# A change to a kernel

A Trainium2 kernel in raw Bass. Each change is traced through the code before it is run; then its result is given, and at the end why.

## The inputs

From the reference program:

~~~python
D_MODEL = 1024
BATCH = 1
SEQ = 256
DEPTH = 1
GRID_W = 64
CTX_LEN = 256
EPS = 1e-6
RET_HEADS = 4
RET_QK_DIM = 128
RET_V_DIM = 256
RET_QK_WIDTH = RET_HEADS * RET_QK_DIM
RET_V_WIDTH = RET_HEADS * RET_V_DIM
RET_CHUNK = 128
ROPE_BASE = 10000.0
HY_WIDTH = 512
HY_SHORT = 3
HY_POS_DIM = 33
HY_BANDS = (HY_POS_DIM - 1) // 2
HY_FFN = 64
HY_DECAY_TARGET = 1e-2
HY_FAST_PCT = 0.3
HY_SLOW_PCT = 1.5
N_GROUPS = 4
EXPERTS_PER_GROUP = 8
N_EXPERTS = N_GROUPS * EXPERTS_PER_GROUP
TOP_K = 2
EXPERT_HIDDEN = 512
MOE_BLOCK = 128
IN_WIDTH = 2 * RET_QK_WIDTH + 2 * RET_V_WIDTH + 3 * HY_WIDTH + 2 * D_MODEL
IN_SPLITS = (RET_QK_WIDTH, 2 * RET_QK_WIDTH, 2 * RET_QK_WIDTH + RET_V_WIDTH, 2 * RET_QK_WIDTH + 2 * RET_V_WIDTH, 2 * RET_QK_WIDTH + 2 * RET_V_WIDTH + 3 * HY_WIDTH, 2 * RET_QK_WIDTH + 2 * RET_V_WIDTH + 3 * HY_WIDTH + D_MODEL)
DEPTH_2 = 2
GROUP_W = D_MODEL // N_GROUPS
HEAD_DIM = 64
N_HEADS = GROUP_W // HEAD_DIM
NA_WIN_ROWS = 8
NA_WIN_COLS = 16
def setup_inputs(seed=0):
    out = dict(first_inputs(seed))
    for name, value in second_inputs(seed + 1).items():
        if name != "x":
            out[name + "_2"] = value
    return out
def setup_inputs(seed=0):
    import zlib
    import numpy as np
    out = dict(_drawn_inputs(seed))
    spreads = {}
    factors = {'norm1_g': 3.118,
     'norm2_g': 2.702,
     'b_in': 4.908,
     'hy_conv_b': 6.227,
     'hy_ffn_b1': 8.0,
     'hy_ffn_freq': 7.681,
     'hy_ffn_b2': 8.0,
     'router_group_b': 8.0,
     'router_expert_b': 7.102,
     'norm1_g_2': 8.0,
     'norm2_g_2': 4.669,
     'na_rpb_2': 59.807,
     'sgu_ln_g_2': 8.0,
     'sgu_ln_b_2': 8.0,
     'sgu_b_2': 8.0,
     'diff_lq1_2': 8.0,
     'diff_lk1_2': 8.0,
     'diff_lq2_2': 8.0,
     'diff_lk2_2': 8.0,
     'diff_subln_g_2': 64.0,
     'final_g_2': 9.064}
    for name, (base, spread) in spreads.items():
        noise = np.random.default_rng([zlib.crc32(name.encode()), seed]).standard_normal(out[name].shape)
        drawn = base * np.exp(spread * noise) if base else spread * noise
        out[name] = jnp.asarray(drawn.astype(out[name].dtype))
    for name, factor in factors.items():
        out[name] = (out[name] * factor).astype(out[name].dtype)
    return out
~~~

## The kernel

This version passes the check below. Parts that the changes do not touch are left out, as marked.

~~~python
from contextlib import ExitStack, contextmanager
import math
import numpy as np
import concourse.bass as bass
from concourse import mybir
F32 = mybir.dt.float32
ALU = mybir.AluOpType
ACT = mybir.ActivationFunctionType
AX_X = mybir.AxisListType.X
P = 128
D = 1024
DT = D // P
# ... lines 13 to 16 left out
HEADS = 4
# ... lines 18 to 34 left out
LAYERS = 2
GW = 256
# ... lines 37 to 39 left out
D_FF = 4 * D
FT = D_FF // P
# ... lines 42 to 55 left out
def offsets(table):
    out, at = {}, 0
# ... lines 58 to 61 left out
def build(nc, a, out):
    ctx = ExitStack()
    with ctx:
        def sem(name):
            return ctx.enter_context(nc.semaphore(name))
        def sb(name, shape, scope=ctx):
            return scope.enter_context(nc.sbuf_tensor(name, shape, F32))
        bank = [ctx.enter_context(nc.psum_tensor(f"bank{i}", [P, 512], F32)) for i in range(8)]
# ... lines 70 to 75 left out
        def plan(name, views):
            first = len(chunks)
            chunks.extend(views)
            at[name] = (first, len(views))
        at = {}
        def plan_both(name, views, beside, after):
            at[name], at[name + "_beside"] = [], []
            rest = list(beside)
            for i, v in enumerate(views):
                at[name].append(len(chunks))
                chunks.append(v)
                for _ in range(after[i]):
                    at[name + "_beside"].append(len(chunks))
                    chunks.append(rest.pop(0))
            assert not rest
        ADA0 = 4
        PAIRS = FT // 2
        LATE_CHUNKS = range(5, 12)
        ROW_CHUNKS = [(1, j) for j in range(4)] + [(0, j) for j in range(3)] + [(None, j) for j in range(8)]
        def features_first(name, j):
            return a[name][j].rearrange("p (i k) -> p i k", k=D)
# ... lines 97 to 156 left out
        plan("ada2_tail", [wide("ada_w_2", 4, 1)])
        for l in range(LAYERS):
            in_chunk.append({})
            for _, section in IN_ORDER[l]:
                if section not in in_chunk[l]:
# ... lines 162 to 171 stand in the diff
            if c in in_tmp:
                slot_of.append(None)
                load_no.append(None)
# ... lines 175 to 188 left out
        freed = {}
        settled = set()
        issued = [0]
        def chunk_tile(c, cols):
            n = chunks[c].shape[1] * chunks[c].shape[2]
            if c in in_tmp:
                return tmp[:, in_tmp[c]:in_tmp[c] + 4, :].rearrange("p a c -> p (a c)").rearrange("p (k n) -> p k n", n=cols)
            return ring[:, slot_of[c] * SLOT:slot_of[c] * SLOT + n].rearrange("p (k n) -> p k n", n=cols)
        def wait_chunk(pe, c):
            if c in in_tmp:
                pe.wait_ge(S("tmp_loaded"), 32)
                return
            pe.wait_ge(slot_loaded[slot_of[c]], 16 * load_no[c])
        def load_ahead(sp, last, upto=None):
            while issued[0] < (len(chunks) if upto is None else upto):
                c = issued[0]
                if c in in_tmp:
                    sp.wait_ge(S("moe_gather"), 1)
                    sp.dma_start(chunk_tile(c, chunks[c].shape[2]), chunks[c]).then_inc(S("tmp_loaded"), 16)
                    issued[0] += 1
                    continue
                if before_it[c] and before_it[c][-1] > last:
                    break
                for b in before_it[c]:
                    if b not in settled:
                        sp.wait_ge(*freed[b])
                sp.dma_start(chunk_tile(c, chunks[c].shape[2]), chunks[c]).then_inc(slot_loaded[slot_of[c]], 16)
                issued[0] += 1
# ... lines 217 to 221 left out
        def S(name):
            if name not in sems:
                if spare:
                    sems[name] = spare.pop()
                else:
                    sems[name] = sem(f"signal{made[0]}")
                    made[0] += 1
                counts[name] = 0
            return sems[name]
# ... lines 231 to 251 left out
        def all_of(eng, *instructions, order="dve_order"):
            for ins in instructions:
                ins.then_inc(sems[order], 1)
                counts[order] += 1
            eng.wait_ge(sems[order], counts[order])
# ... lines 257 to 265 left out
        cT = sb("cT", [P, DT, T])
        hT = sb("hT", [P, DT, 2 * T])
        tmp = sb("tmp", [P, DT, 2 * T])
# ... lines 269 to 273 left out
        mods = [sb(f"mod{i}", [P, 48, 2]) for i in range(1 + LAYERS)]
# ... lines 275 to 283 left out
        def col(name, i=0, n=1):
            return cols[:, col_at[name][0] + i:col_at[name][0] + i + n]
        class Modulations:
# ... lines 287 to 293 left out
            def pe(self, pe, c, turns=True):
                chunk, _, pair = self.jobs[c]
                wait_chunk(pe, chunk)
# ... lines 297 to 303 left out
                mm.then_inc(S(self.chunk), 1)
# ... lines 305 to 315 left out
            def act(self, act, c):
                act.wait_ge(S(self.chunk), c + 1)
                if c >= self.depth:
                    act.wait_ge(S(self.turns), c - self.depth + 1)
                nc.scalar.copy(self.part[c % self.depth][:, 0:P], self.sum_bank(c)[:, 0:P]).then_inc(S(self.parted), 1)
# ... lines 321 to 333 left out
        def add_ada_bias(mod, lo, hi, bias, n=2):
            return nc.vector.tensor_tensor(mod[:, lo:hi, 0:n], mod[:, lo:hi, 0:n],
                                           bias.rearrange("p (i a) -> p i a", a=1).to_broadcast([P, hi - lo, n]), ALU.add)
# ... lines 337 to 347 left out
        xs, cs = slice(0, T), slice(T, 2 * T)
        with ExitStack() as b1:
# ... lines 350 to 372 left out
            with ExitStack() as br:
# ... lines 374 to 377 left out
                with ExitStack() as qkv:
# ... lines 379 to 449 left out
                    def weigh(dve, s):
                        n, i, m = row_steps[s]
                        chunk, mod, first, conds = row_jobs[n]
                        if i == m == 0:
                            wait_chunk(dve, chunk)
# ... lines 455 to 481 left out
                    with stage() as block:
# ... lines 483 to 485 left out
                        def _(pe):
# ... lines 487 to 496 left out
                            pe.matmul(bank[6][:, 0:T], ones[:, :], hT[:, 0, xs], start=True, stop=True).then_inc(S("x_sum"), 1)
# ... lines 498 to 552 left out
                        def _(sp):
# ... lines 554 to 561 left out
                            sp.dma_start(cT[:, :, :], a["ctxT"]).then_inc(S("ctx_loaded"), 16)
# ... lines 563 to 614 left out
                                all_of(dve, *[nc.vector.tensor_scalar(D_of(h), two_tiles(E1("after")), log_g[:, h:h + 1], None,
                                                                      ALU.mult) for h in range(HEADS)])
# ... lines 617 to 779 left out
                    with stage() as block:
                        @block.tensor
                        def _(pe):
# ... lines 783 to 856 left out
                            wait_chunk(pe, at["hy_o"][0])
# ... lines 858 to 885 left out
                            for i in range(DT):
# ... lines 887 to 896 left out
                                mm.then_inc(S("out_tile"), 1)
                                if i % 4 == 3:
                                    freed[c] = (S("out_tile"), i + 1)
# ... lines 900 to 912 left out
                        def _(sp):
                            load_ahead(sp, at["ret_o"][0], min(in_tmp))
                            sp.wait_ge(S("mix_tile"), MIX)
                            sp.dma_start(cT[:, :, :], a["ctx2T"]).then_inc(S("ctx_loaded"), 16)
                            load_ahead(sp, at["ada2_router"][0], min(in_tmp))
                        @block.vector
                        def _(dve):
                            do = in_turn(dve, "dve_order")
                            tt, stt = nc.vector.tensor_tensor, nc.vector.scalar_tensor_tensor
                            def add_out(i):
                                dve.wait_ge(S("out_tile"), i + 1)
                                stt(out=xT[:, i, :], in0=bank[i % 4][:, 0:T], scalar=mods[0][:, 16 + i, 0:1], in1=xT[:, i, :],
                                    op0=ALU.mult, op1=ALU.add).then_inc(S("out_added"), 1)
                            def add_square(n):
# ... lines 927 to 929 left out
                                tt(tmp[:, n, cs], tmp[:, n - 1, cs], tmp[:, n, cs], ALU.add).then_inc(S("x_sq_added"), 1)
# ... lines 931 to 965 left out
                            tt(ZR, ZR, cross, ALU.subtract).then_inc(S("y_spec"), 1)
# ... lines 967 to 1025 left out
                        def _(act):
# ... lines 1027 to 1033 left out
                            for t in range(TT):
                                act.wait_ge(S("z_turned"), t + 1)
                                nc.scalar.copy(zt[:, t, :], bank[4 + t][:, :]).then_inc(S("zt_ready"), 1)
                            ada.act(act, 0)
                            for n in range(2 * HEADS):
# ... lines 1039 to 1041 left out
                                nc.scalar.copy(ST[:, n, :], bank[4 + n % 2][:, 0:VD]).then_inc(S("state_out"), 1)
                            ada.act(act, 1)
                            for n in range(4):
                                act.wait_ge(S("z_spec"), n + 1)
                                nc.scalar.copy((ZR, ZR, ZS, ZS)[n][:, n % 2, :], bank[n][:, :]).then_inc(S("z_spec_out"), 1)
# ... lines 1047 to 1054 left out
                            for h in range(HEADS):
# ... lines 1056 to 1059 left out
                                nc.scalar.copy(src, bank[h][:, :].rearrange("p (a t) -> p a t", a=2)).then_inc(S("ret_out"), 1)
# ... lines 1061 to 1073 left out
                            for i in range(4):
                                act.wait_ge(S("out_added"), i + 1)
                                nc.scalar.activation(tmp[:, i, cs], xT[:, i, :], ACT.Square).then_inc(S("x_sq"), 1)
# ... lines 1077 to 1090 left out
        with ExitStack() as b2:
# ... lines 1092 to 1138 left out
            PAIR_END = [1, 3, 7, 11]
# ... lines 1140 to 1165 left out
            def unit(u):
                if u < 4:
                    return ("na", *divmod(u, 2))
                pair, n = divmod(u - 4, 4)
# ... lines 1170 to 1257 left out
            def ctx_act(act, g, i):
                if g < CTX_IN + 4:
# ... lines 1260 to 1286 left out
                    if g == 2 and i == 1:
                        act.wait_ge(K("var"), 1)
                        nc.scalar.activation(lnst_c[:, :, 1:2], lnst_c[:, :, 1:2], ACT.Sqrt, bias=eps[:, 0:1],
                                             scale=1.0 / GW).then_inc(K("std"), 1)
                    if g == 2 and i == 3:
                        for j in range(2):
                            act.wait_ge(K("cdft"), j + 1)
                            nc.scalar.copy(yT_c[:, j, :], bank[4 + j][:, 0:T]).then_inc(K("four"), 1)
                elif 0 <= 4 * g + i - CTX_OUT < DT:
                    n = 4 * g + i - CTX_OUT
                    act.wait_ge(K("evac_v"), n + 1)
                    nc.scalar.activation(sq_c[:, n, :], cT[:, n, :], ACT.Square).then_inc(K("n2_sq"), 1)
                elif 0 <= ff_step(g, i) < 32:
                    n = ff_step(g, i)
                    act.wait_ge(K("tile"), FF1_TILE + n + 1)
                    nc.scalar.activation(ff_c(n), ctx_bank(FF1_TILE + n)[:, 0:T], ACT.Relu).then_inc(K("evac_s"), 1)
                elif ff_step(g, i) >= 32 and ff_step(g, i) % 4 == 3:
                    n = (ff_step(g, i) - 32) // 4
                    act.wait_ge(K("evac_v"), DT + n + 1)
                    nc.scalar.activation(hT[:, n, cs], cT[:, n, :], ACT.Square).then_inc(K("n2_sq"), 1)
                elif g == KV_GROUP:
                    act.wait_ge(K("tile"), KV_TILE + i + 1)
                    nc.scalar.copy((nak_1, nav_1)[i // 2][:, i % 2, :], ctx_bank(KV_TILE + i)[:, 0:T]).then_inc(K("evac_s"), 1)
# ... lines 1310 to 1366 left out
            def attend_pe(pe, s):
# ... lines 1368 to 1383 left out
                if s - 3 in PAIR_END:
                    pair = PAIR_END.index(s - 3)
                    v = nav if pair < 2 else dfv
                    pe.wait_ge(K("pt"), s - 2)
                    if pair >= 1:
                        pe.wait_ge(K("y"), pair)
# ... lines 1390 to 1428 left out
            def attend_act(act, s):
# ... lines 1430 to 1437 left out
                if s - 3 in PAIR_END:
                    pair = PAIR_END.index(s - 3)
                    act.wait_ge(K("o"), pair + 1)
# ... lines 1441 to 1468 left out
            def ctx_act_beside(act, g, n):
# ... lines 1470 to 1479 left out
                if (g, n) in NORM_AT:
                    act.wait_ge(K("n2_sum"), NORM_AT.index((g, n)) + 1)
# ... lines 1482 to 1516 left out
            with ExitStack() as s:
# ... lines 1518 to 1559 left out
                with stage() as block:
# ... lines 1561 to 1744 left out
                    def _(sp):
                        sp.dma_start(rows2[:, :], a["rows2"].to_broadcast([P, n_rows2])).then_inc(K("tables"), 16)
                        sp.dma_start(c2[:, :], a["const2"]).then_inc(K("tables"), 16)
                        for h in range(2):
                            sp.dma_start(sgu_b[h * HD:(h + 1) * HD, :, :, :],
                                         a["sgu_b"][h:h + 1].to_broadcast([HD, LAYERS, 2, P])).then_inc(K("tables"), 16)
# ... lines 1751 to 1753 left out
                    def _(act):
                        def rows(q):
                            act.wait_ge(S("moe_gather"), 2 * q + 1)
                            nc.scalar.copy(rowsT[:, 0:4, :], four(side[0])).then_inc(S("moe_rows"), 1)
# ... lines 1758 to 1763 left out
                        nc.scalar.copy(logits, bank[0][0:GROUPS + EXPERTS, 0:T]).then_inc(S("logits_out"), 1)
# ... lines 1765 to 1780 left out
                        with if_over(act):
                            with act.Fori(0, QUADS) as q:
                                with act.Fori(0, QUAD) as x:
                                    with act.Fori(0, HT) as h:
# ... lines 1785 to 1793 left out
                                        nc.scalar.copy(wrow, bank[4][:, 0:T]).then_inc(S("over_act"), 1)
                                        nc.scalar.activation(silu, bank[5][:, 0:T], ACT.Silu).then_inc(S("over_act"), 1)
                        rows(0)
                        for q in range(QUADS + 1):
                            for i in ctx_steps(3 * q):
# ... lines 1799 to 1802 left out
                                if q == QUADS and i < 2:
                                    for k in range(4 * i, 4 * i + 4):
                                        act.wait_ge(S("moe_added"), DT * (QUADS - 1) + k + 1)
                                        nc.scalar.activation(squares[:, k, :], xT[:, k, :], ACT.Square).then_inc(S("x_sq"), 1)
# ... lines 1807 to 1817 left out
                            for i in range(4):
                                ctx_act(act, 3 * q + 2, i)
                                if i == 0:
                                    act.wait_ge(S("moe_turn"), q + 1)
                                    nc.scalar.copy(hidT, four(up[0])).then_inc(S("moe_hidT"), 1)
# ... lines 1823 to 1827 left out
                            nc.scalar.copy(yb[:, 0:512], up[1][:, :]).then_inc(S("moe_y"), 1)
# ... lines 1829 to 2005 left out
            second = b2.enter_context(ExitStack())
            W = sb("second_work", [P, FT, T], second)
            biases = sb("biases", [P, 2 * HEADS, T], second)
            stat_x = sb("stat_x", [P, 2, 3, 2], second)
            lnst = sb("lnst", [P, TT, 2], second)
            gl = sb("gl", [P, LAYERS], second)
            prob_x = [W[:, 4 * i:4 * i + 4, :].rearrange("p (m a) t -> p m (a t)", m=2) for i in range(2)]
            probT_x = W[:, 8:16, :].rearrange("p (m j) t -> p m j t", m=2)
            naq, dfq, aT, su, sv, lnsq = [W[:, i:i + 2, :] for i in range(16, 28, 2)]
            dsq = W[:, 28:30, :]
            yT = tmp[:, 0:4, :].rearrange("p a (b t) -> p (a b) t", t=T)
            spec = tmp[:, 4:6, :]
# ... lines 2018 to 2026 stand in the diff
            DONE_TILES = 2
            ROPE_AT = [TILES[l].index(("x", 8, 0)) for l in range(LAYERS)]
            ATTEND_AT = [TILES[l].index(("x", 8, 1)) + 1 for l in range(LAYERS)]
            GELU_AT = [TILES[l].index(("x", 4, 1)) for l in range(LAYERS)]
# ... lines 2031 to 2039 left out
            PAIR_END_X = [3, 7, 9, 11]
            PAIR_Y = (6, 7, 2, 3)
            def unit_x(u):
                if u >= DF_UNITS:
                    return ("na", *divmod(u - DF_UNITS, 2))
                pair, n = divmod(u, 4)
# ... lines 2046 to 2059 left out
            SEVEN = ("11", "S2T2", "S3T3", "22T4", "12", "S1T1", "S4B22")
            SEVEN_BANK = {"11": 3, "12": 4, "S2T2": 5, "S3T3": 6, "22T4": 7, "S1T1": 2, "S4B22": 0}
            LAST_PAIRS = (PAIRS - 2, PAIRS - 1)
            STEPS_FF2 = PAIRS - 2
            SUMS = 8
            DONES = 8
            ADDS = 9
            two = lambda x: x.rearrange("p (c t) -> p c t", t=T)
            sum_space = [[two(tmp[:, i, :]) for i in range(3)] + [tmp[:, 3, i * P:(i + 1) * P] for i in range(3)],
                         [two(tmp[:, 4 + i, :]) for i in range(3)] + [tmp[:, 7, i * P:(i + 1) * P] for i in range(3)],
# ... lines 2070 to 2075 stand in the diff
                return bank[0 if norm % 2 else 3][:, 0:T]
            def turned_bank(i):
                return bank[(3, 5, 6, 7)[i // 2]][:, (i % 2) * T:(i % 2 + 1) * T]
# ... lines 2079 to 2085 stand in the diff
                A11, A12, S3, A22 = hidden(j)
                B11, T3, B21, B22 = weights(l, j)
                return {"11": (A11, B11), "12": (A12, B21), "S2T2": (S2, T2), "S3T3": (S3, T3), "22T4": (A22, T4),
                        "S1T1": (S1, T1), "S4B22": (S4, B22)}
            def store(sp):
                for h in range(2):
                    sp.wait_ge(S("final_unit"), 4 * (h + 1))
                    sp.dma_start(out[:, 4 * h:4 * h + 4, :], hT[:, 4 * h:4 * h + 4, 0:T]).then_inc(S("stored"), 16)
# ... lines 2094 to 2100 stand in the diff
                        stream, section, h = TILES[l][n]
                        c = in_chunk[l][section]
                        where = [i for i, t in enumerate(TILES[l]) if t[1] == section]
# ... lines 2104 to 2109 left out
                        w = chunk_tile(c, GW)
# ... lines 2111 to 2124 left out
                    def attend(l, s):
                        if s < UNITS:
# ... lines 2127 to 2129 left out
                            if s == DF_UNITS:
                                pe.wait_ge(S("in_out"), IN_BEFORE[l] + TILES[l].index(("x", 2, 1)) + 1)
# ... lines 2132 to 2146 left out
                        if s - 3 in PAIR_END_X:
                            pair = PAIR_END_X.index(s - 3)
                            v = dfv if pair < 2 else nav
                            pe.wait_ge(S("pt"), TURNS * l + turned(s - 3))
                            if pair >= 1:
                                pe.wait_ge(S("y"), 4 * l + pair)
                            if pair == 0:
                                pe.wait_ge(S("in_out"), IN_BEFORE[l] + TILES[l].index(("x", 8, 1)) + 1)
                                if l == 1:
                                    pe.wait_ge(S("in_out"), IN_BEFORE[l] + TILES[l].index(("c", 8, 1)) + 1)
                            if pair == 2:
                                pe.wait_ge(S("in_out"), IN_BEFORE[l] + TILES[l].index(("x", 3, 1)) + 1)
# ... lines 2159 to 2211 left out
                    def sum_of_squares(norm):
# ... lines 2213 to 2218 left out
                        mm.then_inc(S("norm_sum"), 1)
                    def out_products(l):
# ... lines 2221 to 2227 left out
                        def ended(mm, n):
                            mm.then_inc(S("out_tile"), 1)
                            if n % 2 == 1:
                                freed[f[n // 2]] = (S("out_tile"), DT * l + n + 1)
# ... lines 2232 to 2251 left out
                    def product(l, j, name, halves=(0, 1)):
                        a_side, b_side = operands(l, j)[name]
                        if name == SEVEN[-1]:
                            for h in halves:
                                mm = pe.matmul(bank[h][:, 0:T], a_side, b_side[:, h * T:(h + 1) * T], start=j == 0,
                                               stop=j == PAIRS - 1)
                            return mm
                        return pe.matmul(bank[SEVEN_BANK[name]][:, :], a_side, b_side, start=j == 0, stop=j == PAIRS - 1)
                    def turn(l, c, added, first, tokens, which=range(4)):
                        pe.wait_ge(S("ff2_added"), ADDS * l + added)
# ... lines 2262 to 2274 stand in the diff
                            for k in range(DT):
                                if n == 0:
                                    pe.wait_ge(S("raw"), DT * l + k + 1)
                                if n == RAW_TILES:
                                    pe.wait_ge(S("h"), 16 * l + k + 1)
                                if n < RAW_TILES:
                                    mm = pe.matmul(bank[n][:, 0:T + 1], w[:, k, (n % 2) * P:(n % 2 + 1) * P], x_raw[:, k, :],
                                                   start=k == 0, stop=k == DT - 1)
                                else:
                                    mm = pe.matmul(ff_bank(n), w[:, k, (n % 2) * P:(n % 2 + 1) * P], hT[:, k, xs],
                                                   start=k == 0, stop=k == DT - 1)
                                if n == 0 and k == 4:
# ... lines 2287 to 2304 stand in the diff
                                mm = product(l, j, name)
                            mm.then_inc(S("ff2_done"), 1)
                            if name == "12":
                                turn(l, C21, 4, 0, P)
                            if name == "S1T1":
                                turn(l, C11, 5, 0, 0).then_inc(S("ff2_turned"), 1)
                        for h in range(2):
                            for j in LAST_PAIRS:
# ... lines 2313 to 2319 stand in the diff
                    for l in range(LAYERS):
                        for n in range(DONE_TILES if l == 0 else 0, len(TILES[l])):
                            in_tile(l, n)
# ... lines 2323 to 2339 left out
                def _(sp):
# ... lines 2341 to 2345 left out
                                    .then_inc(S("biases_loaded"), 16)
                    sp.dma_start(cond_row[:, :], a["cond_rows"][2:3, :].to_broadcast([P, D])).then_inc(S("cond_row_loaded"), 16)
                    load_biases(0)
# ... lines 2349 to 2355 stand in the diff
                    def in_evac(l, n):
                        stream, section, h = TILES[l][n]
                        half_of = slice(0, T) if stream == "x" else slice(T, 2 * T)
# ... lines 2359 to 2370 left out
                    def heads_squared(l):
                        act.wait_ge(S("y"), 4 * l + 2)
                        nc.scalar.activation(dsq, yT[:, 6:8, :], ACT.Square).then_inc(S("dsq"), 1)
                    def attend(l, s):
                        if s - 3 in PAIR_END_X:
                            pair = PAIR_END_X.index(s - 3)
                            act.wait_ge(S("o"), 4 * l + pair + 1)
                            nc.scalar.copy(yT[:, PAIR_Y[pair], :], pair_bank(pair)[:, 0:T]).then_inc(S("y"), 1)
# ... lines 2379 to 2395 left out
                    def deviation(l):
                        act.wait_ge(S("var"), l + 1)
                        nc.scalar.activation(lnst[:, :, 1:2], lnst[:, :, 1:2], ACT.Sqrt, bias=eps[:, 0:1],
                                             scale=1.0 / GW).then_inc(S("std"), 1)
                    def root(count):
                        act.wait_ge(S("norm_sum"), count)
                        nc.scalar.activation(rstd[:, xs], sum_bank(count - 1), ACT.Sqrt, bias=eps[:, 0:1], scale=1.0 / D)\
                            .then_inc(S("root"), 1)
                    def shifted(mod, sh, count):
                        for k in range(DT):
# ... lines 2406 to 2411 stand in the diff
                            .then_inc(S("ff1_out"), 1)
                    for l in range(LAYERS):
                        mod = mods[1 + l]
# ... lines 2415 to 2426 left out
                        for s in range(len(TILES[l]) - ATTEND_AT[l], STEPS_X):
                            if s == STEPS_X - 1:
# ... lines 2429 to 2431 left out
                                for j in range(2):
                                    act.wait_ge(S("cdft"), 2 * l + j + 1)
                                    nc.scalar.copy(yT[:, j, :], bank[j][:, 0:T]).then_inc(S("four"), 1)
                            attend(l, s)
                        for n in range(DT):
                            act.wait_ge(S("out_out"), DT * l + n + 1)
                            nc.scalar.activation(sq[:, n, :], xT[:, n, :], ACT.Square).then_inc(S("sq"), 1)
                        root(2 * l + 1)
                        raw_relu(l, 0)
# ... lines 2441 to 2449 stand in the diff
                        root(2 * l + 2)
                        if l == 0:
                            shifted(mods[2], 0, DT)
                @block.vector
                def _(dve):
# ... lines 2455 to 2472 left out
                    def attend(l, s):
                        if s < UNITS:
                            kind, h, t = unit_x(s)
                            for m in range(2):
                                dve.wait_ge(S("score"), 2 * UNITS * l + 2 * s + m + 1)
                                if kind == "na":
                                    if s == DF_UNITS and m == 0:
                                        dve.wait_ge(S("windowed"), 8 * (l + 1))
# ... lines 2481 to 2525 left out
                    def windowed(l):
                        dve.wait_ge(S("biases_loaded"), 256 * (l + 1))
                        for n in range(2 * HEADS):
                            v = biases[:, n, :].rearrange("p (i c) -> p i c", c=GRID_W)
                            tt(v, v, C2("window").rearrange("p (a c) -> p a c", a=1).to_broadcast([P, 4, GRID_W]), ALU.add)\
                                .then_inc(S("windowed"), 1)
                    def residual(l, p, chunk, i):
                        return stt(out=xT[:, i, :], in0=p, scalar=mods[1 + l][:, chunk * 8 + i, 0:1], in1=xT[:, i, :],
                                   op0=ALU.mult, op1=ALU.add)
                    def sums(l, j):
                        before = SUMS * (PAIRS * l + j)
# ... lines 2537 to 2550 stand in the diff
                        tt(B12, B22, B12, ALU.subtract).then_inc(S("ff2_sums"), 1)
                        dve.wait_ge(S("ff2_sums"), before + 1)
                        tt(S2, S1, A11, ALU.subtract).then_inc(S("ff2_sums"), 1)
                        dve.wait_ge(S("ff2_sums"), before + 2)
                        tt(T2, B22, T1, ALU.subtract).then_inc(S("ff2_sums"), 1)
                        dve.wait_ge(S("ff2_sums"), before + 5)
# ... lines 2557 to 2562 stand in the diff
                        def add(out, in0, in1, done, after, op=ALU.add):
                            dve.wait_ge(S("ff2_done"), DONES * l + done)
                            dve.wait_ge(S("ff2_added"), ADDS * l + after)
# ... lines 2566 to 2570 left out
                        dve.wait_ge(S("ff2_done"), DONES * l + 1)
# ... lines 2572 to 2576 left out
                        add(C12, U2, p["S1T1"], 6, 2)
                        add(C22, U3, p["S1T1"], 6, 3)
# ... lines 2579 to 2581 left out
                        add(C12[:, T:2 * T], C12[:, T:2 * T], bank[1][:, 0:T], 8, 6)
                        for i in range(1, DT):
                            if i in (4, 6):
# ... lines 2585 to 2596 stand in the diff
                            wait_chunk(dve, chunk)
                        w = chunk_tile(chunk, D)[:, i, :]
                        stt(out=w, in0=w, scalar=1.0, in1=cond_row[:, :], op0=ALU.mult, op1=ALU.mult,
                            accum_out=mods[2][:, 4 * LATE_CHUNKS[n] + i, 0:1]).then_inc(S("late_weighed"), 1)
# ... lines 2601 to 2613 left out
                    for l in range(LAYERS):
# ... lines 2615 to 2637 left out
                        for n in range(DT):
                            dve.wait_ge(S("out_tile"), DT * l + n + 1)
# ... lines 2640 to 2646 left out
                        dve.wait_ge(S("root"), 2 * l + 1)
                        all_of(dve, nc.vector.reciprocal(rstd[:, xs], rstd[:, xs]))
                        raw_scaled(l, 0)
# ... lines 2650 to 2671 stand in the diff
                            dve.wait_ge(S("root"), 2)
                            all_of(dve, nc.vector.reciprocal(rstd[:, xs], rstd[:, xs]))
                            scaled()
                    dve.wait_ge(S("root"), 2 * LAYERS)
                    all_of(dve, nc.vector.reciprocal(rstd[:, xs], rstd[:, xs]))
                    for k in range(DT):
                        stt(out=hT[:, k, xs], in0=xT[:, k, :], scalar=col("final_g_2", k), in1=rstd[:, xs], op0=ALU.mult,
# ... lines 2679 to 2802 left out
~~~

## The check

Each version is built for the chip and then run in the instruction-level simulator with its race detector on. The run must end, and the outputs must be finite and agree with the reference within bounds. A version can fail by a data race, a semaphore race, a deadlock, NaN or inf, wrong values, a read of memory that it has not written, or a refusal by the build. The simulator fills memory that was never written with NaN and refuses most reads of bytes that still belong to an earlier tile. The race detector takes semaphore waits and drains, with what follows from them, as order. Queue order serves between TensorE's matmuls and transposes, except in the row-tile case below; on another engine it does not order a compute instruction's write after an earlier compute instruction's read, whatever the distance. It also counts as data races, when nothing orders them, two engines on one PSUM bank and 32-partition quadrant, reads included; two matmuls from different row tiles of one tiling mode into one bank and quadrant; and two Pool instructions in which different Q7 cores both read or both write the same 16 partitions, the cores being counted from each operand's start partition. A wait on an engine's compute instruction covers its earlier compute instructions. Most reads of SBUF or PSUM bytes last written under another tensor's name are refused, padding included.

## Change 1, to the kernel above

~~~diff
--- before.py
+++ after.py
@@ -162,10 +162,13 @@
                     in_chunk[l][section] = len(chunks)
                     chunks.append(in2_views[l][section])
             plan_both(f"out2_{l}", [wide("w_out_2", j, l, n=GW) for j in range(4)], [], [0] * 4)
-            beside = [features_first("ada_wT_2_1", j) for j in LATE_CHUNKS] if l == 0 else []
+            late = [features_first("ada_wT_2_1", j) for j in LATE_CHUNKS]
+            beside = [late[0:4], late[5:7]][l]
             plan_both(f"ff1_{l}", [wide("w_ff1_2", j, l, n=GW) for j in range(16)], beside,
-                      [int(j % 2 == 1 and j // 2 < len(beside)) for j in range(16)])
-            plan(f"ff2_{l}", [a["w_ff2_pairs"][l, j].rearrange("p (u m) -> p u m", u=2) for j in range(PAIRS)])
+                      [int(j % 4 == 1 and j // 4 < len(beside)) for j in range(16)])
+            beside = [late[4:5], []][l]
+            plan_both(f"ff2_{l}", [a["w_ff2_pairs"][l, j].rearrange("p (u m) -> p u m", u=2) for j in range(PAIRS)], beside,
+                      [int(j == 1 and len(beside) > 0) for j in range(PAIRS)])
         slot_of, load_no, before_it = [], [], []
         owner, loads, free = [None] * SLOTS, [0] * SLOTS, 0
         for c, v in enumerate(chunks):
@@ -2018,9 +2021,14 @@
             sq = tmp[:, 4:8, :].rearrange("p a (b t) -> p (a b) t", t=T)
             cond_row = sb("cond_row", [P, D], second)
             ff_shift = sb("ff_shift", [P, 4], second)
+            late_chunks = at["ff1_0_beside"] + at["ff2_0_beside"] + at["ff1_1_beside"]
             late_steps = [(n, i) for n in range(len(LATE_CHUNKS)) for i in range(4)]
+            LATE_FIRST, LATE_SECOND = 16, 20
             RAW_TILES = 3
-            LATE_FROM = RAW_TILES + 1
+            WHOLE_TILES = RAW_TILES + 1
+            FIRST_COUPLE, COUPLES = WHOLE_TILES // 2, FT // 2 - WHOLE_TILES // 2
+            UP_SUMS, TOKEN_SUMS, HIDDEN_READY = 4, 4, 1 + COUPLES
+            token_sums = sb("token_sums", [P, 2 * HEADS, P], second)
             x_raw = W[:, 22:31, :].rearrange("p a t -> p (a t)")[:, 0:DT * (T + 1)].rearrange("p (k n) -> p k n", n=T + 1)
             TILES = [[(s, n, h) for s, n in order for h in range(2)] for order in IN_ORDER]
             IN_BEFORE = [0, len(TILES[0])]
@@ -2070,6 +2078,30 @@
                          [hT[:, 2 * i:2 * i + 2, xs] for i in range(3)] + [hT[:, 6, 0:P], hT[:, 6, P:T], hT[:, 7, 0:P]]]
             quad = [W[:, 2 * i:2 * i + 2, :].rearrange("p a t -> p (a t)") for i in range(4)]
             C11, C12, C22, C21 = quad
+            quarter = lambda x, k, h: x[:, 4 * k:4 * k + 4, h * P:(h + 1) * P]
+            of_quarters = lambda x: x.rearrange("p (k t) -> p k t", k=4)
+            def token_quarters():
+                h = hT[:, :, xs]
+                held = cT[:, 4:8, :].rearrange("p (i a) t -> p i (a t)", i=2)
+                return {"B11": quarter(h, 0, 0), "B12": quarter(h, 0, 1), "B21": quarter(h, 1, 0), "B22": quarter(h, 1, 1),
+                        "T1": of_quarters(held[:, 0, :]), "T2": of_quarters(held[:, 1, :]),
+                        "T3": token_sums[:, 0:4, :], "T4": token_sums[:, 4:8, :]}
+            def up_quarters(l, p):
+                w = chunk_tile(at[f"ff1_{l}"][p], GW)
+                S1, S2, S4 = [of_quarters(tmp[:, 4 * (p % 2) + i, :]) for i in range(3)]
+                return {"A11": quarter(w, 0, 0), "A12": quarter(w, 1, 0), "A21": quarter(w, 0, 1), "A22": quarter(w, 1, 1),
+                        "S1": S1, "S2": S2, "S3": quarter(w, 0, 1), "S4": S4}
+            UP_SEVEN = (("A11", "B11"), ("A12", "B21"), ("S1", "T1"), ("S3", "T3"), ("S2", "T2"), ("A22", "T4"), ("S4", "B22"))
+            UP_AT = (0, 1, 5, 6, 2, 4, 3)
+            def up_bank(p, i, n=1):
+                b = (bank[4], bank[5]) if p % 2 == 0 else (bank[0], bank[1])
+                return b[i // 4][:, (i % 4) * P:(i % 4 + n) * P]
+            first_product = lambda p: tmp[:, 4 * (p % 2) + 3, 3 * P:4 * P]
+            carried = tmp[:, 7, 0:2 * P]
+            def coupled(l, p):
+                return COUPLES * l + p - FIRST_COUPLE + 1
+            def hidden_ready(l, n):
+                return HIDDEN_READY * l + (1 if n < WHOLE_TILES else n // 2 - FIRST_COUPLE + 2)
             def added_squares(norm):
                 return 4 if norm == 2 * LAYERS - 1 else DT - 1
             def sum_bank(norm):
@@ -2079,7 +2111,7 @@
             def hidden(j):
                 return W[:, j, 0:P], W[:, PAIRS + j, 0:P], W[:, j, P:T], W[:, PAIRS + j, P:T]
             def weights(l, j):
-                w = chunk_tile(at[f"ff2_{l}"][0] + j, D)
+                w = chunk_tile(at[f"ff2_{l}"][j], D)
                 return w[:, 0, 0:512], w[:, 0, 512:D], w[:, 1, 0:512], w[:, 1, 512:D]
             def operands(l, j):
                 T1, T2, T4, S1, S2, S4 = sum_space[j % 3]
@@ -2094,7 +2126,7 @@
                 sp.wait_ge(S("stored"), 32)
             with stage() as block:
                 for s, (n, _) in enumerate(late_steps):
-                    freed[at["ff1_0_beside"][n]] = (S("late_weighed"), s + 1)
+                    freed[late_chunks[n]] = (S("late_weighed"), s + 1)
                 @block.tensor
                 def _(pe):
                     def in_tile(l, n):
@@ -2262,13 +2294,31 @@
                         for i in which:
                             mm = pe.transpose(turned_bank(first + i)[:, tokens:tokens + P], c[:, i * P:(i + 1) * P], ident)
                         return mm
+                    def up_couple(l, p):
+                        wait_chunk(pe, at[f"ff1_{l}"][p])
+                        if p == FIRST_COUPLE + 1:
+                            pe.wait_ge(S("ff1_out"), WHOLE_TILES * (l + 1))
+                        if p >= FIRST_COUPLE + 2:
+                            pe.wait_ge(S("up_combined"), coupled(l, p - 2))
+                        q = token_quarters() | up_quarters(l, p)
+                        for n, (w, x) in enumerate(UP_SEVEN):
+                            if n == 2:
+                                pe.wait_ge(S("up_sums"), UP_SUMS * coupled(l, p))
+                                if p == FIRST_COUPLE:
+                                    pe.wait_ge(S("token_sums"), TOKEN_SUMS * (l + 1))
+                            for k in range(4):
+                                mm = pe.matmul(up_bank(p, UP_AT[n]), q[w][:, k, :], q[x][:, k, :], start=k == 0, stop=k == 3)
+                            if n == 0:
+                                mm.then_inc(S("up_first"), 1)
+                        mm.then_inc(S("up_couple"), 1)
+                        freed[at[f"ff1_{l}"][p]] = (S("up_couple"), coupled(l, p))
                     def feed_forward(l):
-                        chunk1, f1 = at[f"ff1_{l}"], at[f"ff2_{l}"][0]
-                        for n in range(FT):
+                        chunk1, chunk2 = at[f"ff1_{l}"], at[f"ff2_{l}"]
+                        for n in range(WHOLE_TILES):
                             if n % 2 == 0:
                                 wait_chunk(pe, chunk1[n // 2])
                             if n >= 3:
-                                pe.wait_ge(S("ff1_out"), FT * l + n - 2)
+                                pe.wait_ge(S("ff1_out"), WHOLE_TILES * l + n - 2)
                             w = chunk_tile(chunk1[n // 2], GW)
                             if n == 0:
                                 pe.wait_ge(S("out_out"), DT * l + 7)
@@ -2287,18 +2337,20 @@
                                     sum_of_squares(2 * l)
                             mm.then_inc(S("ff1_tile"), 1)
                             if n % 2 == 1:
-                                freed[chunk1[n // 2]] = (S("ff1_tile"), FT * l + n + 1)
+                                freed[chunk1[n // 2]] = (S("ff1_tile"), WHOLE_TILES * l + n + 1)
+                        for p in range(FIRST_COUPLE, FT // 2):
+                            up_couple(l, p)
                         for j in range(PAIRS - 2):
-                            wait_chunk(pe, f1 + j)
+                            wait_chunk(pe, chunk2[j])
                             pe.wait_ge(S("ff2_sums"), SUMS * (PAIRS * l + j + 1))
                             for name in SEVEN:
-                                if j == 0 and name == "S1T1":
-                                    pe.wait_ge(S("ff1_out"), FT * (l + 1))
+                                if j == 0 and name in ("S2T2", "S4B22"):
+                                    pe.wait_ge(S("up_combined"), COUPLES * (l + 1) - (1 if name == "S2T2" else 0))
                                 mm = product(l, j, name)
                             mm.then_inc(S("ff2_step"), 1)
-                            freed[f1 + j] = (S("ff2_step"), STEPS_FF2 * l + j + 1)
+                            freed[chunk2[j]] = (S("ff2_step"), STEPS_FF2 * l + j + 1)
                         for j in LAST_PAIRS:
-                            wait_chunk(pe, f1 + j)
+                            wait_chunk(pe, chunk2[j])
                         pe.wait_ge(S("ff2_sums"), SUMS * PAIRS * (l + 1))
                         for name in SEVEN[:-1]:
                             for j in LAST_PAIRS:
@@ -2313,7 +2365,7 @@
                                 mm = product(l, j, SEVEN[-1], (h,))
                             mm.then_inc(S("ff2_done"), 1)
                         for j in LAST_PAIRS:
-                            freed[f1 + j] = (S("ff2_done"), DONES * (l + 1))
+                            freed[chunk2[j]] = (S("ff2_done"), DONES * (l + 1))
                         turn(l, C22, 7, 4, P)
                         turn(l, C12, 8, 4, 0, (0, 1)).then_inc(S("ff2_turned"), 1)
                         turn(l, C12, 9, 4, 0, (2, 3)).then_inc(S("ff2_turned"), 1)
@@ -2349,7 +2401,7 @@
                     load_ahead(sp, at["ff1_0"][0] - 1)
                     sp.wait_ge(S("exp"), 2 * UNITS)
                     load_biases(1)
-                    load_ahead(sp, at["ff2_1"][0] + 15)
+                    load_ahead(sp, at["ff2_1"][-1])
                     store(sp)
                 @block.scalar
                 def _(act):
@@ -2406,6 +2458,12 @@
                             act.wait_ge(S("scaled"), count + k + 1)
                             nc.scalar.activation(hT[:, k, xs], hT[:, k, xs], ACT.Identity, bias=mod[:, sh + k, 0:1])\
                                 .then_inc(S("h"), 1)
+                    def couple_squared(l, p):
+                        h = W[:, 2 * p:2 * p + 2, :]
+                        act.wait_ge(S("up_combined"), coupled(l, p))
+                        nc.scalar.activation(h, h, ACT.Relu).then_inc(S("up_relu"), 1)
+                        act.wait_ge(S("up_relu"), coupled(l, p))
+                        nc.scalar.activation(h, h, ACT.Square).then_inc(S("ff_ready"), 1)
                     def raw_relu(l, n):
                         act.wait_ge(S("raw_scaled"), RAW_TILES * l + n + 1)
                         nc.scalar.activation(W[:, n, :], W[:, n, :], ACT.Relu, bias=ff_shift[:, n:n + 1])\
@@ -2441,9 +2499,18 @@
                         shifted(mod, 24, 16 * l)
                         for n in range(1, RAW_TILES):
                             raw_relu(l, n)
-                        for n in range(RAW_TILES, FT):
-                            act.wait_ge(S("ff1_tile"), FT * l + n + 1)
+                        for n in range(RAW_TILES, WHOLE_TILES):
+                            act.wait_ge(S("ff1_tile"), WHOLE_TILES * l + n + 1)
                             nc.scalar.activation(W[:, n, :], ff_bank(n), ACT.Relu).then_inc(S("ff1_out"), 1)
+                        act.wait_ge(S("ff1_out"), WHOLE_TILES * (l + 1))
+                        nc.scalar.activation(W[:, 0:WHOLE_TILES, :], W[:, 0:WHOLE_TILES, :], ACT.Square)\
+                            .then_inc(S("ff_ready"), 1)
+                        for p in range(FIRST_COUPLE, FT // 2):
+                            act.wait_ge(S("up_first"), coupled(l, p))
+                            nc.scalar.copy(first_product(p), up_bank(p, 0)).then_inc(S("up_first_out"), 1)
+                            if p > FIRST_COUPLE:
+                                couple_squared(l, p - 1)
+                        couple_squared(l, FT // 2 - 1)
                         for i in range(DT):
                             act.wait_ge(S("ff2_out"), DT * l + i + 1)
                             nc.scalar.activation(sq[:, i, :], xT[:, i, :], ACT.Square).then_inc(S("sq"), 1)
@@ -2537,14 +2604,12 @@
                         T1, T2, T4, S1, S2, S4 = sum_space[j % 3]
                         A11, A12, A21, A22 = hidden(j)
                         B11, B12, B21, B22 = [two(w) for w in weights(l, j)]
-                        wait_chunk(dve, at[f"ff2_{l}"][0] + j)
-                        dve.wait_ge(S("ff_ready"), FT * l + PAIRS + j + 1)
+                        wait_chunk(dve, at[f"ff2_{l}"][j])
+                        dve.wait_ge(S("ff_ready"), hidden_ready(l, PAIRS + j))
                         if j >= 3:
                             dve.wait_ge(S("ff2_step"), STEPS_FF2 * l + j - 2)
-                        elif j == 2:
-                            dve.wait_ge(S("ff1_tile"), FT * (l + 1))
                         else:
-                            dve.wait_ge(S("norm_sum"), 2 * l + 1)
+                            dve.wait_ge(S("up_couple"), coupled(l, FT // 2 - (2 if j == 0 else 1)))
                         tt(S1, A21, A22, ALU.add).then_inc(S("ff2_sums"), 1)
                         tt(T1, B12, B11, ALU.subtract).then_inc(S("ff2_sums"), 1)
                         tt(A21, A11, A21, ALU.subtract).then_inc(S("ff2_sums"), 1)
@@ -2557,6 +2622,40 @@
                         tt(S4, A12, S2, ALU.subtract).then_inc(S("ff2_sums"), 1)
                         dve.wait_ge(S("ff2_sums"), before + 6)
                         tt(T4, T2, B21, ALU.subtract).then_inc(S("ff2_sums"), 1)
+                    def token_summed(l):
+                        q = token_quarters()
+                        dve.wait_ge(S("h"), 16 * l + DT)
+                        tt(q["T1"], q["B12"], q["B11"], ALU.subtract).then_inc(S("token_sums"), 1)
+                        tt(q["T3"], q["B22"], q["B12"], ALU.subtract).then_inc(S("token_sums"), 1)
+                        dve.wait_ge(S("token_sums"), TOKEN_SUMS * l + 1)
+                        tt(q["T2"], q["B22"], q["T1"], ALU.subtract).then_inc(S("token_sums"), 1)
+                        dve.wait_ge(S("token_sums"), TOKEN_SUMS * l + 3)
+                        tt(q["T4"], q["B21"], q["T2"], ALU.subtract).then_inc(S("token_sums"), 1)
+                    def up_summed(l, p):
+                        q = up_quarters(l, p)
+                        before = UP_SUMS * (coupled(l, p) - 1)
+                        wait_chunk(dve, at[f"ff1_{l}"][p])
+                        if p >= FIRST_COUPLE + 2:
+                            dve.wait_ge(S("up_couple"), coupled(l, p - 2))
+                        else:
+                            dve.wait_ge(S("norm_sum"), 2 * l + 1)
+                            dve.wait_ge(S("out_tile"), DT * (l + 1))
+                        tt(q["S1"], q["A21"], q["A22"], ALU.add).then_inc(S("up_sums"), 1)
+                        dve.wait_ge(S("up_sums"), before + 1)
+                        tt(q["S2"], q["S1"], q["A11"], ALU.subtract).then_inc(S("up_sums"), 1)
+                        tt(q["S3"], q["A11"], q["A21"], ALU.subtract).then_inc(S("up_sums"), 1)
+                        dve.wait_ge(S("up_sums"), before + 2)
+                        tt(q["S4"], q["A12"], q["S2"], ALU.subtract).then_inc(S("up_sums"), 1)
+                    def combined(l, p):
+                        low, high = W[:, 2 * p, :], W[:, 2 * p + 1, :]
+                        pair = lambda x: x.rearrange("p (i t) -> p i t", i=2)
+                        both = lambda x: x.rearrange("p (i t) -> p i t", i=1).to_broadcast([P, 2, P])
+                        dve.wait_ge(S("up_first_out"), coupled(l, p))
+                        dve.wait_ge(S("up_couple"), coupled(l, p))
+                        all_of(dve, tt(pair(low), both(first_product(p)), pair(up_bank(p, 1, 2)), ALU.add))
+                        all_of(dve, tt(pair(carried), both(low[:, P:2 * P]), pair(up_bank(p, 5, 2)), ALU.add))
+                        tt(pair(high), both(carried[:, P:2 * P]), pair(up_bank(p, 4, 2)), ALU.add)
+                        tt(low[:, P:2 * P], carried[:, 0:P], up_bank(p, 3), ALU.add).then_inc(S("up_combined"), 1)
                     def combine(l):
                         p = {name: bank[b][:, :] for name, b in SEVEN_BANK.items()}
                         P1, U2, U3 = C11, C12, C22
@@ -2585,12 +2684,12 @@
                                 dve.wait_ge(S("ff2_turned"), 3 * l + i // 2)
                             finish(i)
                     def raw_scaled(l, n):
-                        dve.wait_ge(S("ff1_tile"), FT * l + n + 1)
+                        dve.wait_ge(S("ff1_tile"), WHOLE_TILES * l + n + 1)
                         nc.vector.tensor_copy(ff_shift[:, n:n + 1], bank[n][:, T:T + 1])
                         tt(W[:, n, :], bank[n][:, 0:T], rstd[:, xs], ALU.mult).then_inc(S("raw_scaled"), 1)
                     def late_weigh(s):
                         n, i = late_steps[s]
-                        chunk = at["ff1_0_beside"][n]
+                        chunk = late_chunks[n]
                         if s == 0:
                             dve.wait_ge(S("cond_row"), 1)
                         if i == 0:
@@ -2650,22 +2749,31 @@
                         scaled()
                         for n in range(1, RAW_TILES):
                             raw_scaled(l, n)
-                        for n in range(FT):
-                            dve.wait_ge(S("ff1_out"), FT * l + n + 1)
-                            tt(W[:, n, :], W[:, n, :], W[:, n, :], ALU.mult).then_inc(S("ff_ready"), 1)
-                            if l == 0 and 0 <= n - LATE_FROM < len(late_steps):
-                                late_weigh(n - LATE_FROM)
-                            if l == 0 and n == FT - 1:
-                                dve.wait_ge(S("late_weighed"), len(late_steps))
-                                all_of(dve, add_ada_bias(mods[2], 16, 48, col("ada_b_2", 64, 32), 1))
-                            if l == 0 and n == 4:
+                        token_summed(l)
+                        up_summed(l, FIRST_COUPLE)
+                        up_summed(l, FIRST_COUPLE + 1)
+                        for p in range(FIRST_COUPLE, FT // 2):
+                            combined(l, p)
+                            if p + 2 < FT // 2:
+                                up_summed(l, p + 2)
+                            else:
+                                sums(l, p + 2 - FT // 2)
+                            if l == 0 and p == FIRST_COUPLE + 1:
                                 nc.vector.tensor_copy(nak[:, :, cs], nak_1).then_inc(S("na_keys"), 1)
-                            if l == 0 and n == 24:
-                                windowed(1)
-                            if n in (26, 29):
-                                sums(l, (26, 29).index(n))
+                            if l == 0:
+                                late_weigh(p - FIRST_COUPLE)
+                            if l == 1 and LATE_SECOND + p - FIRST_COUPLE < len(late_steps):
+                                late_weigh(LATE_SECOND + p - FIRST_COUPLE)
                         for j in range(2, PAIRS):
                             sums(l, j)
+                            if l == 0 and COUPLES + j - 2 < LATE_SECOND:
+                                late_weigh(COUPLES + j - 2)
+                            if l == 0 and j == 9:
+                                windowed(1)
+                            if j == 10:
+                                lo, hi = ((16, 16 + LATE_SECOND), (16 + LATE_SECOND, 48))[l]
+                                dve.wait_ge(S("late_weighed"), (LATE_SECOND, len(late_steps))[l])
+                                all_of(dve, add_ada_bias(mods[2], lo, hi, col("ada_b_2", 48 + lo, hi - lo), 1))
                         combine(l)
                         if l == 0:
                             gain_of(mods[2], 8, col("norm1_g_2", 8, 8))
~~~

### Trace

1. The diff, hunk by hunk.
   - Chunk plan: the seven late `ada_wT_2_1` chunks split 4 / 1 / 2 over `ff1_0`, `ff2_0`, `ff1_1`, and `ff2` becomes an index list.
   - Names: `late_chunks`, `WHOLE_TILES` = 4, `FIRST_COUPLE` = 2, `COUPLES` = 14, and a new SBUF tensor `token_sums`.
   - Helpers: `token_quarters`, `up_quarters`, `UP_SEVEN`, `UP_AT`, `up_bank` (banks 4, 5 or 0, 1), `first_product`, and `carried` = `tmp[:, 7, 0:256]`.
   - `weights`, `freed` and `load_ahead` move to list indices.
   - PE: `up_couple`, with semaphores `up_first`, `up_couple`, `up_sums`, `token_sums`; the first ff2 steps wait on `up_combined`.
   - ACT: one Square over four tiles, a copy into `first_product`, then Relu and Square per couple.
   - DVE: `token_summed`, `up_summed`, `combined`, new waits in `sums`, late steps rescheduled, and the `mods[2]` bias split in two.

2. Is the seven-product algebra right? P1 is at 0, P2 at 1, S2T2 at 2, S4B22 at 3, A22T4 at 4, S1T1 at 5, S3T3 at 6. `pair(low)` gives P1+P2 = C11 and P1+S2T2 = U2. `carried` gives U2+S1T1 and U2+S3T3 = U3. `pair(high)` gives U3+A22T4 and U3+S1T1. T4 is `B21 - T2`, so adding is the right sign for C21. The last line adds S4B22 to U2+S1T1 for C12. The arithmetic closes.

3. Counts. `coupled(0, 2)` = 1, `coupled(0, 15)` = 14, `coupled(1, 2)` = 15. `ff_ready` gets 1 + 14 = 15 increments a layer. `hidden_ready(0, 16)` = 8 - 2 + 2 = 8, reached after the one Square of the whole tiles plus couples 2 to 8, and couple 8 is the one holding tiles 16 and 17. `hidden_ready(0, 31)` = 15. PE's j = 0 waits for 13 and then 14 `up_combined`; 14 comes from `combined(15)`, which waits only on `up_couple` 14 and `up_first_out` 14, both earlier than PE's j = 0. No cycle appears there.

4. PSUM in `up_couple`, couple p = 2. `up_bank(2, i)` picks `b[i // 4]` from `(bank[4], bank[5])`, so indices 0 to 3 lie in bank 4 and 4 to 6 in bank 5. Item n = 0 writes bank 4, columns 0 to 127, and ends with `mm.then_inc(S("up_first"), 1)`. Item n = 1 has `UP_AT[1]` = 1: bank 4, columns 128 to 255. Between the two PE has no wait, because the first one is under `if n == 2`.

5. What does ACT do on that signal? `act.wait_ge(S("up_first"), coupled(l, p))` passes at 1. Then `nc.scalar.copy(first_product(p), up_bank(p, 0))` reads bank 4, columns 0 to 127, on all 128 partitions. Could any wait keep PE's n = 1 matmuls out until the copy is done? PE waits on `up_sums`, `token_sums`, `up_combined` of p - 2, `ff1_out` and chunk loads. `up_first_out` is waited on only by DVE in `combined`. The four k matmuls of n = 1 are therefore unordered with the copy. The page "PSUM — Partial Sum Buffer" of the Trainium skill says that TensorE writing and ScalarE reading one bank and 32-partition quadrant at once collide even at disjoint columns; the check counts this as a data race.

6. Later items of the same couple. n = 2 and 3 go to bank 5. n = 4 (`S2`, index 2) and n = 6 (`S4`, index 3) return to bank 4, again with no wait on `up_first_out`. For a middle couple, p = 9, the banks are 0 and 1 and the pattern is the same: index 0 and indices 1, 2, 3 share bank 0. For p = 15 likewise. The conflict stands on every one of the 28 couples. The `up_sums` wait at n = 2 orders only DVE's sums.

7. DVE reads of PSUM in `combined(p)`: it waits `up_couple` for p, so PE is finished with both banks, and `up_first_out`, so ACT is finished too. Couple p + 1 uses the other two banks, and couple p + 2 waits for `up_combined` of p. This pair closes.

8. `carried` against ff2's sums. At p = 15 the loop runs `combined(15)` and then `sums(l, 1)`. The last line of `combined` reads `carried[:, 0:P]` = `tmp[:, 7, 0:128]`. `sum_space[1]` makes S1 = `tmp[:, 7, 0:128]`, and `tt(S1, A21, A22, ALU.add)` writes it next. The waits between are the chunk load, `ff_ready` 8 and `up_couple` 14. None follows the last read of `combined(15)`. Is a same-engine write after a read ordered by the queue? The check says not on VectorE. The existing `tt(A21, A11, A21, ...)` after S1's read is an in-place form and does not answer this one. A second unordered pair, met later.

9. `carried` from couple to couple: the first `all_of` of the next `combined` waits past the earlier readers, so that reuse closes. `up_summed(l, p + 2)` overwrites S1, S2, S4 of p after `up_couple` of p, and its own DVE reads lie before the `all_of` waits of `combined(p)`. It closes as well.

10. Late modulation. Steps 0 to 13 run in layer 0's couples and 14 to 19 at j = 2 to 7; steps 20 to 27 run in layer 1 at p = 2 to 9. Step (n, i) writes column `4 * LATE_CHUNKS[n] + i`, so steps 0 to 19 fill 20 to 39. The layer-0 bias covers `(16, 16 + LATE_SECOND)` = 16 to 35. Columns 36 to 39 get theirs at j = 10 of layer 1. With shift at 24 and gate at 40, columns 32 to 39 are the second scale, needed before layer 1's feed-forward. The lines applying that gain are left out, but they must precede the products, so the scale seems to miss its bias. This could show as wrong values if the run reached its comparison with a nonzero `ada_b_2`.

11. Weighing. The earliest fault is step 5, in layer 0's first couple: TensorE writes bank 4 while ScalarE may read it, with no wait from either side. It needs no unseen line. The S1 and `carried` overlap is another race, and the missing bias comes only at the output comparison. The forecast is a data race, as a PSUM bank conflict.

Verdict before the run: it fails with a data race (chance of passing: 3 in 100).

### Result

The version failed with a data race.

~~~text
PsumBankConflict: PSUM bank conflict (core 0): Activation READ(bank4) and the earlier PE WRITE(bank4) both use PSUM bank 4, partitions 0-31, and nothing orders them: the earlier instruction is PE instruction #3473 and engine Activation is only synchronized with PE instructions through #3469.
Prior Instruction I-7421 :  PE Matmult out=[dt.float32@bank4_set+128:[[512, 128], [1, 128]]] in=[dt.float32@hT_set+3584:[[4096, 128], [1, 128]], dt.float32@ring_set+1792:[[20480, 128], [1, 128]]] start_tensor_calc=False stop_tensor_calc=True tile_size=(128, 128) tile_position=(0, 0) 
Current Instruction I-9612 : ACT TensorCopy wait:S[signal62]>=1 out=[dt.float32@tmp_set+1920:[[4096, 128], [1, 128]]] in=[dt.float32@bank4_set:[[512, 128], [1, 128]]]  update:S[signal104]++1
  Fi
~~~

## Trying a fix

Step 5 found this fault: PE #3473 is the last matmul of n = 1, on bank4+128, while Activation is synchronized only through #3469, the end of n = 0. The message is cut after its update field. PE needs `up_first_out`; steps 8 and 10 are mended too.

~~~diff
--- before.py
+++ after.py
@@ -2303,4 +2303,6 @@
                         q = token_quarters() | up_quarters(l, p)
                         for n, (w, x) in enumerate(UP_SEVEN):
+                            if n == 1:
+                                pe.wait_ge(S("up_first_out"), coupled(l, p))
                             if n == 2:
                                 pe.wait_ge(S("up_sums"), UP_SUMS * coupled(l, p))
@@ -2611,4 +2613,6 @@
                         else:
                             dve.wait_ge(S("up_couple"), coupled(l, FT // 2 - (2 if j == 0 else 1)))
+                            if j == 1:
+                                dve.wait_ge(S("up_combined"), coupled(l, FT // 2 - 1))
                         tt(S1, A21, A22, ALU.add).then_inc(S("ff2_sums"), 1)
                         tt(T1, B12, B11, ALU.subtract).then_inc(S("ff2_sums"), 1)
@@ -2772,5 +2776,5 @@
                                 windowed(1)
                             if j == 10:
-                                lo, hi = ((16, 16 + LATE_SECOND), (16 + LATE_SECOND, 48))[l]
+                                lo, hi = ((16, 20 + LATE_SECOND), (20 + LATE_SECOND, 48))[l]
                                 dve.wait_ge(S("late_weighed"), (LATE_SECOND, len(late_steps))[l])
                                 all_of(dve, add_ada_bias(mods[2], lo, hi, col("ada_b_2", 48 + lo, hi - lo), 1))
~~~

With the wait, n = 1 and every later product of a couple follow ScalarE's copy. That copy needs only n = 0 and older couples, so no cycle arises. The `up_combined` wait orders `sums(l, 1)` after the last reads of `carried`. The bias now covers 16 to 39, then 40 to 47, matching the weighed columns. The new bank, ring and left-out `cT` uses have not run this far, so a hidden fault remains the main risk. Chance of passing: 77 in 100.

The patched version passed the check.

The patched version passed, though it was not run on a chip. The bank wait cures the fault and gives up ScalarE's copy overlapping the couple's other products. The `carried` and bias hunks were not tested alone, and the bias one rests on left-out gain lines. "needs only n = 0 and older couples" is false for couple 2: ACT first passes `act.wait_ge(S("ff1_out"), WHOLE_TILES * (l + 1))`. Those tiles come before couple 2 on TensorE, so still no cycle arises.

## Why change 1 failed

The rule is in the check: two engines on one PSUM bank and quadrant need order, whatever their columns. Before the change, PE signalled a tile when it was complete and waited for `ff1_out` of three tiles earlier before the next use, with `ff_bank` likely rotating the banks. For `carried` the rule is that the DVE queue does not order a write after an earlier read. A chip would be exposed too: the PSUM page measured error 1004 and wrong reads for overlapping TensorE-write and ScalarE-read streams.

The trace in hindsight. Steps 4 and 5 decided it. Step 8's `carried` overlap stands on the printed code. No message names it, so it is only likely that the check would have reported it; the patched version closes it with a wait for `up_combined` of couple 15 before `sums(l, 1)`.

Step 10 recounts correctly: columns 20 to 39 are written by step 19, but the first bias ends at 35. Its claim that the gain precedes the products rests on left-out lines. Step 11 expects the missing bias to show at the output comparison. That is not shown: whether `ada_b_2` is zero is not printed.

To carry over. When a signal is moved earlier so that ScalarE or VectorE can read part of a PSUM bank while TensorE goes on, list every matmul issued after the signal and check that none targets that bank and quadrant, whatever its columns, before the read is waited for.
